# A change to a kernel

A Trainium2 kernel in raw Bass. Each change is traced through the code before it is run; then its result is given, and at the end why.

## The inputs

From the reference program:

~~~python
D_MODEL = 1024
BATCH = 1
SEQ = 512
DEPTH = 1
N_META = 16
BLOCK_Q = 128
A_HEADS = 8
A_HEAD_DIM = 64
A_WIDTH = A_HEADS * A_HEAD_DIM
IDX_HEADS = 8
IDX_DIM = 64
TOPK_MAX = 256
B_HEADS = 8
B_NOPE = 64
B_ROPE = 32
B_V = 64
B_WIDTH = B_HEADS * B_V
Q_LORA = 256
KV_LORA = 128
ROPE_THETA = 10000.0
REL_BUCKETS = 32
REL_MAX_DIST = 128
D_MIX = A_WIDTH + B_WIDTH
IN_SPLITS = (
    A_WIDTH,
    A_WIDTH,
    A_WIDTH,
    A_WIDTH,
    IDX_HEADS * IDX_DIM,
    IDX_DIM,
    IDX_HEADS,
    Q_LORA,
    KV_LORA,
    B_ROPE,
    B_WIDTH,
)
D_IN = sum(IN_SPLITS)
IN_OFFSETS = tuple(int(v) for v in np.cumsum(IN_SPLITS)[:-1])
ALPHA = (2.0 * DEPTH) ** 0.25
BETA = (8.0 * DEPTH) ** -0.25
LN_EPS = 1e-5
RMS_EPS = 1e-6
NEG = float(np.finfo(np.float32).min)
kernel_name = "hymba_dsa_mla_deepnorm"
_drawn_inputs = setup_inputs
def setup_inputs(seed: int = 0) -> dict:
    key = jax.random.key(seed)
    ks = jax.random.split(key, 16)
    f32 = jnp.float32
    nrm = lambda k, shape: jax.random.normal(k, shape, dtype=f32)
    return {
        "x": nrm(ks[0], (BATCH, SEQ, D_MODEL)),
        "meta_tokens": nrm(ks[1], (N_META, D_MODEL)),
        "ln_emb_g": 1.0 + 0.02 * nrm(ks[2], (D_MODEL,)),
        "ln_emb_b": 0.02 * nrm(ks[3], (D_MODEL,)),
        "w_in": nrm(ks[4], (DEPTH, D_MODEL, D_IN)) * D_MODEL ** -0.5,
        "w_uq": nrm(ks[5], (DEPTH, Q_LORA, B_HEADS * (B_NOPE + B_ROPE))) * Q_LORA ** -0.5,
        "q_norm_g": 1.0 + 0.02 * nrm(ks[6], (DEPTH, Q_LORA)),
        "w_ukv": nrm(ks[7], (DEPTH, KV_LORA, B_HEADS * (B_NOPE + B_V))) * KV_LORA ** -0.5,
        "kv_norm_g": 1.0 + 0.02 * nrm(ks[8], (DEPTH, KV_LORA)),
        "rel_bias": 0.2 * nrm(ks[9], (REL_BUCKETS, A_HEADS)),
        "w_out": nrm(ks[10], (DEPTH, D_MIX, D_MODEL)) * (D_MIX ** -0.5) * BETA,
        "ln_post_g": 1.0 + 0.02 * nrm(ks[11], (DEPTH, D_MODEL)),
        "ln_post_b": 0.02 * nrm(ks[12], (DEPTH, D_MODEL)),
    }
def setup_inputs(seed=0):
    import zlib
    import numpy as np
    out = dict(_drawn_inputs(seed))
    spreads = {}
    factors = {'ln_emb_g': 2.732,
     'ln_emb_b': 2.824,
     'q_norm_g': 8.0,
     'kv_norm_g': 8.0,
     'rel_bias': 8.0,
     'ln_post_g': 2.829,
     'ln_post_b': 2.887}
    for name, (base, spread) in spreads.items():
        noise = np.random.default_rng([zlib.crc32(name.encode()), seed]).standard_normal(out[name].shape)
        drawn = base * np.exp(spread * noise) if base else spread * noise
        out[name] = __import__('jax').numpy.asarray(drawn.astype(out[name].dtype))
    for name, factor in factors.items():
        out[name] = (out[name] * factor).astype(out[name].dtype)
    return out
~~~

## The kernel

This version passes the check below. Parts that the changes do not touch are left out, as marked.

~~~python
import math
from contextlib import ExitStack
import concourse.bass as bass
import concourse.mybir as mybir
import numpy as np
F32 = mybir.dt.float32
F32R = mybir.dt.float32r
BF16 = mybir.dt.bfloat16
ALU = mybir.AluOpType
ACT = mybir.ActivationFunctionType
AX_X = mybir.AxisListType.X
P = 128
D = 1024
DC = D // P
META = 16
NQ = 512
T = META + NQ
QT = NQ // P
TILES = [(4, META), (0, P), (1, P), (2, P), (3, P)]
CUT = (512, 512, 512, 320)
HIGH_BY_DVE = (2, 4, 6)
HEADS = 8
HD = 64
PAIRS = HEADS // 2
ROPE = 32
QL = 256
KVL = 128
TOPK = 128
PICKED = TOPK - META
ROUNDS = PICKED // 8
BUCKETS = 32
ALPHA = 2.0 ** 0.25
LN_EPS = 1e-5
RMS_EPS = 1e-6
SCALE_A = HD ** -0.5
SCALE_B = (HD + ROPE) ** -0.5
SCALE_W = HEADS ** -0.5
MASKED = -float(2.0 ** 100)
FUTURE = -1e38
TAKEN = -3.4e38
QA, KA, VA, GA, QI, KI, WI, CQ, CKV, KPE, GB = 0, 512, 1024, 1536, 2048, 2560, 2624, 2632, 2888, 3016, 3048
CHUNKS = [(128 * j, min(128, T - 128 * j)) for j in range(5)]
NK = [META + 128 * (i + 1) for i in range(QT)]
POFF = [0, 144, 416, 816]
PW = 1344
SOFF = [800, 0, 1024, 272]
UNITS = [[3, 1, 0], [2]]
CO = [0, 512, 912, 1184, 1328]
IOFF = [896, 1024, 512, 0]
IW = 1280
VECW = 656
RING = 4
RAW = 3
BLOCKS = ([("cq", 0), ("cq", 1), ("ckv", 0), ("kpe", 0), ("ki", 0)] + [("qi", p) for p in range(PAIRS)]
          + [("gate", c) for c in range(DC)] + [("uqpe", 0), ("uv", 0), ("uqk", 1)])
BLOCKS += [("va", 0), ("va", 1), ("va", 2), ("va", 3), ("uqk", 3)]
for _p in range(PAIRS):
    BLOCKS += [("qa", _p), ("ka", _p)]
BLOCKS += [("out", g) for g in range(8)]
WIDE = {("cq", 0), ("ckv", 0), ("va", 0), ("va", 2)}
EXTRA = [("out", 4), ("out", 5)]
NB = {b: n for n, b in enumerate(BLOCKS)}
UP = [(("uv", 0), 4), (("uqk", 1), 0), (("uqk", 1), 3), (("uqk", 3), 0)]
SLOT, PREV = [], []
_pos, _owner = 0, {}
for _b in BLOCKS:
    if _b in WIDE and _pos % 2:
        _pos += 1
    if _b in EXTRA:
        SLOT.append(RING + EXTRA.index(_b))
        PREV.append(None)
        continue
    SLOT.append(_pos % RING)
    PREV.append(_owner.get(_pos % RING))
    _owner[_pos % RING] = len(SLOT) - 1
    _pos += 1
LOW_BY_DVE = [n >= NB["qa", 1] and b not in (("out", 1), ("out", 3)) for n, b in enumerate(BLOCKS)]
def last_reader(b):
    kind, n = BLOCKS[b]
    return {"cq": ("cq", 0, 4), "ckv": ("ckv", 0, 4), "kpe": ("ckv", 0, 4), "ki": ("ki", 0, 1),
            "uqpe": ("qpe", 1, 1), "uv": ("kn", 0, 1), "uqk": ("kn", 2 if n == 1 else 3, 1), "va": ("va", n // 2, 4),
            "ka": ("ka", n, 1), "out": ("out", n, 3)}.get(kind, (kind, n, 0))
def schedule():
    order, loaded = [], [0]
    def need(block, extra=0):
        while loaded[0] < len(BLOCKS) and (loaded[0] <= NB[block] or extra):
            prev = PREV[loaded[0]]
            if (prev is not None and ("J",) + last_reader(prev) not in order
                    or BLOCKS[loaded[0]] in EXTRA and ("S", 2 * HEADS - 1) not in order):
                assert loaded[0] > NB[block], (block, BLOCKS[prev])
                break
            extra -= loaded[0] > NB[block]
            order.append(("W", loaded[0]))
            loaded[0] += 1
    def job(kind, n=0, m=0, extra=1):
        block = {"cq": ("cq", 1), "ckv": ("kpe", 0), "ki": ("ki", 0), "qpe": ("uqpe", 0), "uv": ("uv", 0),
                 "qn": UP[n % PAIRS][0], "kn": UP[n % PAIRS][0], "va": ("va", 2 * n + 1)}.get(kind, (kind, n))
        need(block)
        order.append(("J", kind, n, m))
        need(block, extra)
    for t in range(5):
        job("cq", 0, t)
    for t in range(5):
        job("ckv", 0, t)
    order.append(("RMS",))
    job("ki", 0, 0)
    job("ki", 0, 1)
    job("qi", 0)
    job("qi", 1)
    order.append(("LOW", 0))
    job("gate", 0)
    order.append(("LOW", 1))
    rounds = list(range(ROUNDS))
    for h in range(HEADS):
        order.append(("I", h))
        if h in (2, 4):
            job("gate", h // 2)
        if h in (1, 3):
            job("qi", h // 2 + 2)
        if h % 2:
            order.append(("RES", h // 2))
    for c in range(3, DC):
        job("gate", c)
        order.append(("TOPK", rounds.pop(0)))
        if c % 2:
            order.append(("TOPK", rounds.pop(0)))
    for g in range(2):
        job("qpe", g, 0)
        job("qpe", g, 1)
    order.append(("TOPK", rounds.pop(0)))
    for t in range(5):
        job("uv", 0, t)
    order.append(("ZERO",))
    job("qn", 0)
    job("kn", 0, 0)
    job("kn", 0, 1)
    va = [(g, t) for g in range(2) for t in range(5)]
    outs = [(g, t) for g in range(4) for t in range(QT)]
    for g in range(2 * HEADS):
        p = (g % HEADS) // 2
        more = p + 1 < PAIRS
        if g < HEADS:
            jobs = [("va", *va.pop(0)) for _ in range((2, 1, 1, 1, 2, 1, 2, 0)[g])]
            if g % 2 and more:
                jobs = [("qn", p + 1)] + jobs + [("kn", p + 1, 0), ("kn", p + 1, 1)]
            if g == HEADS - 1:
                jobs = [("qa", 0), ("ka", 0, 0), ("ka", 0, 1)]
        elif more:
            jobs = [("ka", p + 1, 0), ("ka", p + 1, 1)] if g % 2 else [("qa", p + 1)]
        else:
            jobs = [("out", *outs.pop(0)) for _ in range(6)]
        order += [("S", g), ("X", g)]
        values = [("PV", g - 2)] if g >= 2 else []
        if g < HEADS - 1:
            order += [("R", g)]
            if g == 0:
                order.append(("TOPK", rounds.pop(0)))
            if jobs[0][0] == "qn":
                job(*jobs.pop(0), extra=0)
            order += values
        elif not more:
            order += values
            job(*jobs.pop(0), extra=0)
# ... lines 164 to 168 left out
        for j in jobs:
            job(*j, extra=int(j[0] == "out"))
        if HEADS - 1 <= g and more:
            order += values
        if g:
            order.append(("TP", g - 1))
        need(BLOCKS[0], 2)
        if g < HEADS and rounds:
            order.append(("TOPK", rounds.pop(0)))
        if g == HEADS - 3:
            assert not rounds
            order.append(("MASK",))
        if g == 2 * HEADS - 3:
# ... lines 182 to 201 left out
ORDER = schedule()
JOBS = [s[1:] for s in ORDER if s[0] == "J"]
NJ = {j: n for n, j in enumerate(JOBS)}
EMPTY = {"cq": (1, 0), "ckv": (1, 0), "ki": (2, 2), "qi": (2, 2), "gate": (1, 0), "qpe": (0, 1), "uv": (1, 0),
         "qn": (1, 1), "kn": (1, 1), "va": (1, 0), "qa": (2, 2), "ka": (4, 4), "out": (0, 1)}
BY_ACT, BY_DVE = [0], [0]
for _j in JOBS:
    BY_ACT.append(BY_ACT[-1] + EMPTY[_j[0]][0])
    BY_DVE.append(BY_DVE[-1] + EMPTY[_j[0]][1])
BLOCK_OF = {"cq": lambda n, m: [("cq", 0), ("cq", 1)], "ckv": lambda n, m: [("ckv", 0), ("kpe", 0)],
# ... lines 212 to 214 left out
MIXED = [s[1] for s in ORDER if s[0] == "MIX"]
LAST_JOB = [NJ[last_reader(_b)] for _b in range(len(BLOCKS))]
LAST_IN_JOB = max(n for n, j in enumerate(JOBS) if j[0] != "out")
TOPK_OPS = 2 * QT
def build(nc, x, meta, ln_emb_g, ln_emb_b, rel_bias, ln_post_g, ln_post_b, weights, gains, onehot, cos_t,
          sin_t, out):
    bias_dram = nc.dram_tensor("bias_by_distance", (HEADS, P, VECW), F32, kind="Internal").ap()
    ctx = ExitStack()
    with ctx:
        def sb(name, shape, dt=F32, into=None):
            return (into or ctx).enter_context(nc.sbuf_tensor(name, shape, dt))
        def sem(name):
            return ctx.enter_context(nc.semaphore(name))
# ... lines 228 to 290 left out
        ps_s = ctx.enter_context(nc.psum_tensor("ps_s", [P, 1536], F32))
        ps_t = ctx.enter_context(nc.psum_tensor("ps_t", [P, 1024], F32))
        ps_o = ctx.enter_context(nc.psum_tensor("ps_o", [P, 512], F32))
        ps_j = ctx.enter_context(nc.psum_tensor("ps_j", [P, 2, 512], F32))
# ... lines 295 to 326 left out
        job_mm = sem("job_mm")
        job_act = sem("job_act")
        job_dve = sem("job_dve")
        rope_t = sem("rope_t")
# ... lines 331 to 358 left out
        def hbank(c):
            return (ps_s[:, 512:1024], ps_o[:, :], ps_t[:, 512:1024], ps_j[:, 1, :])[c % 4]
        def lbank(k):
            return (ps_s if k % 2 == 0 else ps_t)[:, 0:T]
        def cells(buf, b):
            kind = BLOCKS[b][0]
            rows = {"uv": 7, "uqk": 6 if BLOCKS[b][1] == 1 else 3}.get(kind, DC)
            cols = {"kpe": 72, "ki": HD}.get(kind, P)
            return buf[:, 0:rows, 0:cols]
        def raw_of(b):
            return cells(raw[:, b % RAW, :, :], b)
        def ring_of(high, b):
            buf, slot = (wh if high else wl), SLOT[b]
            if slot >= RING:
                buf, slot = (wxh if high else wxl), slot - RING
            return cells(buf[:, :, slot * P:slot * P + P], b)
        def low_made(eng, b):
            eng.wait_ge(w_low, LOW_BY_DVE[:b + 1].count(False))
            if any(LOW_BY_DVE[:b + 1]):
                eng.wait_ge(w_low_dve, LOW_BY_DVE[:b + 1].count(True))
        def slot_free(eng, b):
            if PREV[b] is not None:
                eng.wait_ge(job_mm, LAST_JOB[PREV[b]] + 1)
            if SLOT[b] >= RING:
                eng.wait_ge(s_neg, 4 * HEADS)
        def low_part(eng, b, done):
            eng.wait_ge(w_high, b + 1)
            slot_free(eng, b)
            eng.tensor_tensor(ring_of(False, b), raw_of(b), ring_of(True, b).bitcast(F32),
                              ALU.subtract).then_inc(done, 1)
        def high_part(act, b):
            act.wait_ge(raw_in[b % RAW], 16 * (b // RAW + 1))
            slot_free(act, b)
            act.activation(ring_of(True, b), raw_of(b), ACT.Copy).then_inc(w_high, 1)
        def q_free(act, kind, n):
            if kind == "qi" and n >= 2:
                act.wait_ge(i_mm, 3 * (2 * n - 2))
            if kind == "qa":
                act.wait_ge(i_mm, 3 * HEADS)
                if n >= 2:
                    act.wait_ge(s_mm, 2 * (HEADS + 2 * n - 2))
        def k_free(act, n):
            if n:
                act.wait_ge(s_mm, 2 * (HEADS + 2 * n))
            else:
                act.wait_ge(s_mm, 2 * HEADS)
                act.wait_ge(job_mm, NJ["kn", PAIRS - 1, 1] + 1)
                act.wait_ge(rope_t, 2)
                act.wait_ge(low_dve, 5)
                act.wait_ge(qpe_in, 32 * PAIRS)
        block = ctx.enter_context(nc.Block())
        @block.sync
        def _(sp):
# ... lines 412 to 416 left out
            sp.dma_start(oh_sb, onehot).then_inc(oh_in, 16)
            for b in range(len(BLOCKS)):
                if b >= RAW:
                    low_made(sp, b - RAW)
# ... lines 421 to 440 left out
        def _(pool):
# ... lines 442 to 455 left out
            for stage, *arg in ORDER:
                if stage == "W":
                    if not LOW_BY_DVE[arg[0]]:
                        low_part(pool, arg[0], w_low)
                elif stage == "RES":
# ... lines 461 to 470 left out
                elif stage == "R":
                    g = arg[0]
                    k = g % 2
                    for n, i in enumerate(UNITS[0] + UNITS[1]):
                        a = pr[:, k, POFF[i]:POFF[i] + NK[i]]
                        if n in (0, 3):
# ... lines 477 to 487 left out
        def _(act):
            def spread_bias(h):
                src = bass.AP(bias_dram.tensor, h * P * VECW, [[VECW - 1, P], [1, T]])
                act.dma_start(bias[:, h, :], src).then_inc(bias_in[h], 16)
# ... lines 492 to 504 left out
            for c in range(DC):
# ... lines 506 to 508 left out
                act.activation(tmp[:, c % 2, :], hbank(c), ACT.Identity, bias=bcol[:, c:c + 1],
                               scale=gcol[:, c:c + 1]).then_inc(h_aff, 1)
                if c not in HIGH_BY_DVE:
                    act.wait_ge(h_aff, c + 1)
                    act.activation(hh[:, c, META:T], tmp[:, c % 2, :], ACT.Copy).then_inc(h_high_act, 1)
# ... lines 514 to 520 left out
            for stage, *arg in ORDER:
# ... lines 522 to 524 left out
                elif stage == "J":
# ... lines 526 to 530 left out
                    if kind == "cq":
                        r = CHUNKS[m][1]
                        act.activation(low[0:r, m, 0:QL], bank[0:r, 0:QL], ACT.Copy).then_inc(job_act, 1)
                    elif kind == "ckv":
                        r = CHUNKS[m][1]
                        act.activation(low[0:r, m, QL:QL + 200], bank[0:r, 0:200], ACT.Copy).then_inc(job_act, 1)
                    elif kind == "ki":
                        for v in range(2):
                            act.activation(ki[HD * v:HD * v + HD, v, 264 * m:264 * m + 264], bank[0:HD, 0:264],
                                           ACT.Copy).then_inc(job_act, 1)
                    elif kind in ("qi", "qa"):
                        q_free(act, kind, n)
                        for e in range(2):
                            act.activation(qs[0:HD, n % 2, e, :], bank[HD * e:HD * e + HD, :], ACT.Copy,
                                           scale=SCALE_A).then_inc(job_act, 1)
                    elif kind == "gate":
                        if n == 0:
                            act.wait_ge(vec_out, 16)
                        act.activation(mix[:, n, :], bank, ACT.Silu).then_inc(job_act, 1)
                    elif kind == "uv":
                        r = CHUNKS[m][1]
                        act.activation(v_b[0:r, m, :], bank[0:r, :], ACT.Copy).then_inc(job_act, 1)
                    elif kind == "qn":
                        act.wait_ge(rope_t, n // 2 + 1)
                        if n:
                            act.wait_ge(s_mm, 4 * n)
                        for e in range(2):
                            r = 32 * ((2 * n + e) % 4)
                            act.dma_start(q_b[HD:HD + 32, e, :], qpe[r:r + 32, n // 2, :]).then_inc(qpe_in, 16)
                        act.activation(q_b[0:HD, 0, :], bank[0:HD, :], ACT.Copy).then_inc(job_act, 1)
                    elif kind == "kn":
                        if n:
                            act.wait_ge(s_mm, 4 * n)
                        act.activation(k_b[0:HD, 0, 264 * m:264 * m + 264], bank[0:HD, 0:264],
                                       ACT.Copy).then_inc(job_act, 1)
                    elif kind == "va":
                        r = CHUNKS[m][1]
                        if n == 0 and m == 0:
                            act.wait_ge(i_mm, 3 * HEADS)
                            act.wait_ge(i_add, 4)
                        act.activation(v_a[0:r, m, 256 * n:256 * n + 256], bank[0:r, 0:256],
                                       ACT.Copy).then_inc(job_act, 1)
                    elif kind == "ka":
                        k_free(act, n)
                        for e in range(2):
                            for v in range(2):
                                act.activation(ks[HD * v:HD * v + HD, e, v, 264 * m:264 * m + 264],
                                               bank[HD * e:HD * e + HD, 0:264], ACT.Copy).then_inc(job_act, 1)
                elif stage == "BIAS":
                    act.wait_ge(vec_out, 16)
# ... lines 581 to 586 left out
                elif stage == "RMS":
                    act.wait_ge(ssq, 10)
                    for k, n in enumerate((QL, KVL)):
                        act.activation(rq[:, k, :], sq[:, k, :], ACT.Sqrt, bias=eps_rms[:, 0:1],
                                       scale=1.0 / n).then_inc(root, 1)
# ... lines 592 to 605 left out
                elif stage == "I":
                    h = arg[0]
                    for u in range(3):
                        act.wait_ge(i_mm, 3 * h + u + 1)
                        if h >= 2:
                            act.wait_ge(i_add, 4 * (h - 1))
                        elif h == 0 and u == 0:
                            act.wait_ge(low_t, 4)
                        w = (512, 512, 256)[u]
                        act.activation(pr[:, h % 2, 512 * u:512 * u + w], ps_s[:, 512 * u:512 * u + w],
                                       ACT.Relu).then_inc(i_relu, 1)
                elif stage == "X":
                    g = arg[0]
                    k = g % 2
                    if HEADS <= g < 2 * HEADS - 1:
                        spread_bias(g - HEADS + 1)
                    for n, i in enumerate(UNITS[0] + UNITS[1]):
                        act.wait_ge(s_neg, 2 * g + (1 if n < 3 else 2))
                        if n == 0 and 2 <= g <= HEADS:
                            act.wait_ge(t_mm, 3 * (g - 1))
                        if n == 0 and g >= 2:
                            act.wait_ge(r_done, 2 * (g - 1))
                        if n == 0 and g < 2:
                            act.wait_ge(i_add, 4 * HEADS)
                        dst = pr[:, k, POFF[i]:POFF[i] + NK[i]]
# ... lines 631 to 643 left out
                    act.activation(pt[:, k, CO[3] + META:CO[3] + META + P], ps_t[:, 256:384],
                                   ACT.Copy).then_inc(t_act, 1)
                elif stage == "MIX":
                    c = arg[0]
                    act.wait_ge(o_mix, PAIRS + 1 + c if c < 4 else c - 3)
                    act.wait_ge(job_mm, LAST_IN_JOB + 1)
                    act.activation(hh[:, c, 0:NQ], mix[:, c, :], ACT.Copy).then_inc(mix_h, 1)
                elif stage == "LNB":
                    t = arg[0]
                    act.wait_ge(stats, 5 + t + 1)
                    act.activation(rstd[:, t:t + 1], mv[:, t, 1:2], ACT.Sqrt, bias=eps_ln[:, 0:1]).then_inc(root, 1)
                    act.wait_ge(shift, 10 + 2 * t + 2)
                    for a, b in ((0, CUT[t]), (CUT[t], D)):
                        y = res[:, t, a:b]
                        act.activation(y, y, ACT.Identity, bias=nmr[:, t:t + 1],
                                       scale=rstd[:, t:t + 1]).then_inc(xn_done, 1)
        @block.vector
        def _(dve):
            dve.memset(eps_ln[:, :], LN_EPS).then_inc(eps, 1)
            dve.memset(eps_rms[:, :], RMS_EPS).then_inc(eps, 1)
            dve.wait_ge(eps, 2)
            for n in range(6):
                if n < 5:
                    t, r = TILES[n]
                    src = x_meta if t == 4 else res[:, t, :]
                    dve.wait_ge(x_in[t], 16)
                    dve.bn_stats(st[0:r, t, 0, :], src[0:r, 0:512]).then_inc(bn_s, 1)
                    dve.bn_stats(st[0:r, t, 1, :], src[0:r, 512:1024]).then_inc(bn_s, 1)
                if n:
                    u, q = TILES[n - 1]
                    dve.wait_ge(root, n)
                    dve.reciprocal(rstd[0:q, u:u + 1], rstd[0:q, u:u + 1]).then_inc(shift, 1)
                if n < 5:
                    dve.wait_ge(bn_s, 2 * n + 2)
                    dve.bn_aggr(mv[0:r, t, :], st[0:r, t, :, :].rearrange("p a b -> p (a b)")).then_inc(stats, 1)
                if n:
                    dve.wait_ge(shift, 2 * n - 1)
                    dve.scalar_tensor_tensor(out=nmr[0:q, u:u + 1], in0=mv[0:q, u, 0:1], scalar=-1.0,
                                             in1=rstd[0:q, u:u + 1], op0=ALU.mult, op1=ALU.mult).then_inc(shift, 1)
            mt = iw[:, 1024:1024 + P].rearrange("p (c n) -> p c n", c=DC)
            pm = ps_t[:, 0:P].rearrange("p (c n) -> p c n", c=DC)
            dve.wait_ge(par_in, 32)
            dve.wait_ge(x_t, 1)
            dve.tensor_tensor(mt, pm, gcol[:, :].unsqueeze(2).broadcast_to((P, DC, META)), ALU.mult).then_inc(meta_s, 1)
            dve.wait_ge(meta_s, 1)
            dve.tensor_tensor(mt, mt, bcol[:, :].unsqueeze(2).broadcast_to((P, DC, META)), ALU.add).then_inc(meta_s, 1)
            dve.wait_ge(meta_s, 2)
            dve.tensor_copy(hh[:, :, 0:META], mt).then_inc(meta_s, 1)
            dve.wait_ge(meta_s, 3)
            dve.tensor_tensor(hl[:, :, 0:META], mt, hh[:, :, 0:META].bitcast(F32), ALU.subtract).then_inc(meta_s, 1)
            for c in range(DC):
                if c in HIGH_BY_DVE:
                    dve.wait_ge(h_aff, c + 1)
                    dve.tensor_copy(hh[:, c, META:T], tmp[:, c % 2, :]).then_inc(h_high, 1)
                    dve.wait_ge(h_high, len([d for d in HIGH_BY_DVE if d <= c]))
                else:
                    dve.wait_ge(h_high_act, c + 1 - len([d for d in HIGH_BY_DVE if d <= c]))
                dve.tensor_tensor(hl[:, c, META:T], tmp[:, c % 2, :], hh[:, c, META:T].bitcast(F32),
                                  ALU.subtract).then_inc(h_low, 1)
            for stage, *arg in ORDER:
                if stage == "W":
                    if LOW_BY_DVE[arg[0]]:
                        low_part(dve, arg[0], w_low_dve)
                elif stage == "J":
                    kind, n, m = arg
                    j = NJ[kind, n, m]
                    bank = ps_j[:, j % 2, :]
                    if EMPTY[kind][1]:
                        dve.wait_ge(job_mm, j + 1)
                    if kind in ("cq", "ckv"):
                        r, k, w = CHUNKS[m][1], int(kind == "ckv"), (KVL if kind == "ckv" else QL)
                        a = low[0:r, m, QL * k:QL * k + w]
                        dve.wait_ge(job_act, BY_ACT[j + 1])
                        if kind == "cq" and m == 0:
                            dve.wait_ge(made, 6)
                        if k or m:
                            dve.wait_ge(ssq, 5 * k + m)
                        dve.tensor_tensor_reduce(tmp[0:r, 1, 0:w], a, a, 1.0, 0.0, ALU.mult, ALU.add,
                                                 sq[0:r, k, m:m + 1]).then_inc(ssq, 1)
                    elif kind == "ki":
                        dve.wait_ge(job_act, BY_ACT[j + 1])
                        s = slice(264 * m, 264 * m + 264)
                        for v in range(2):
                            dve.tensor_tensor(ki[HD - HD * v:P - HD * v, v, s], bank[0:HD, 0:264],
                                              ki[HD * v:HD * v + HD, v, s].bitcast(F32),
                                              ALU.subtract).then_inc(job_dve, 1)
                    elif kind in ("qi", "qa"):
                        dve.wait_ge(job_act, BY_ACT[j + 1])
                        for e in range(2):
                            dve.scalar_tensor_tensor(out=qs[HD:P, n % 2, e, :], in0=bank[HD * e:HD * e + HD, :],
                                                     scalar=SCALE_A, in1=qs[0:HD, n % 2, e, :].bitcast(F32),
                                                     op0=ALU.mult, op1=ALU.subtract).then_inc(job_dve, 1)
                    elif kind == "qpe":
                        tab = sin_sb if m else cos_sb
                        dve.wait_ge(tab_in, 32)
                        if n and not m:
                            dve.wait_ge(rope_t, n)
                        dve.tensor_tensor(tmp[:, m, :], bank, tab[:, META:T], ALU.mult).then_inc(job_dve, 1)
                        if m:
                            dve.wait_ge(job_dve, BY_DVE[j + 1])
                            dve.tensor_tensor(qpe[:, n, :], tmp[:, 0, :], tmp[:, 1, :], ALU.add).then_inc(rope_t, 1)
                    elif kind == "qn":
                        if n:
                            dve.wait_ge(s_mm, 4 * n)
                        dve.tensor_copy(q_b[0:HD, 1, :], bank[HD:P, :]).then_inc(job_dve, 1)
                    elif kind == "kn":
                        if n:
                            dve.wait_ge(s_mm, 4 * n)
                        dve.tensor_copy(k_b[0:HD, 1, 264 * m:264 * m + 264], bank[HD:P, 0:264]).then_inc(job_dve, 1)
                    elif kind == "ka":
                        dve.wait_ge(job_act, BY_ACT[j + 1])
                        s = slice(264 * m, 264 * m + 264)
                        for e in range(2):
                            for v in range(2):
                                dve.tensor_tensor(ks[HD - HD * v:P - HD * v, e, v, s],
                                                  bank[HD * e:HD * e + HD, 0:264],
                                                  ks[HD * v:HD * v + HD, e, v, s].bitcast(F32),
                                                  ALU.subtract).then_inc(job_dve, 1)
                    elif kind == "out":
                        y = res[:, m, 256 * (n % 4):256 * (n % 4) + 256]
                        if n == 0:
                            dve.wait_ge(res_done, 2 * m + 2)
                        if n < 4:
                            dve.scalar_tensor_tensor(out=y, in0=y, scalar=ALPHA, in1=bank[:, 0:256], op0=ALU.mult,
                                                     op1=ALU.add).then_inc(job_dve, 1)
                        else:
                            dve.wait_ge(job_dve, BY_DVE[NJ["out", n - 4, m] + 1])
                            dve.tensor_tensor(y, y, bank[:, 0:256], ALU.add).then_inc(job_dve, 1)
                elif stage == "RMS":
                    dve.wait_ge(root, 7)
                    dve.reciprocal(rq[:, :, :], rq[:, :, :]).then_inc(ssq, 1)
                    dve.wait_ge(ssq, 11)
                    for t, (_, r) in enumerate(CHUNKS):
                        for k, (a, b) in enumerate([(0, QL), (QL, QL + KVL)]):
                            dve.tensor_scalar(low[0:r, t, a:b], low[0:r, t, a:b], rq[0:r, k, t:t + 1], None,
                                              ALU.mult).then_inc(ssq, 1)
                elif stage == "LOW":
                    for c in range(2) if arg[0] == 0 else ():
                        dve.wait_ge(low_act, c + 1)
                        dve.scalar_tensor_tensor(out=cql[:, c, :], in0=lbank(c)[:, META:T], scalar=qg[:, c:c + 1],
                                                 in1=cqh[:, c, :].bitcast(F32), op0=ALU.mult,
                                                 op1=ALU.subtract).then_inc(low_dve, 1)
                    if arg[0] == 0:
                        continue
                    dve.wait_ge(low_act, 3)
                    dve.scalar_tensor_tensor(out=ckl[:, :], in0=lbank(2), scalar=kvg[:, 0:1],
                                             in1=ckh[:, :].bitcast(F32), op0=ALU.mult,
                                             op1=ALU.subtract).then_inc(low_dve, 1)
                    dve.wait_ge(low_act, 4)
                    dve.wait_ge(tab_in, 32)
                    dve.tensor_tensor(k_b[64:96, 0, :], lbank(3)[0:32, :], cos_sb[0:32, :], ALU.mult).then_inc(kp, 1)
                    dve.tensor_tensor(k_b[64:96, 1, :], lbank(3)[32:64, :], sin_sb[32:64, :],
                                      ALU.mult).then_inc(low_dve, 1)
                    dve.wait_ge(kp, 1)
                    dve.wait_ge(low_dve, 4)
                    dve.tensor_tensor(k_b[64:96, 0, :], k_b[64:96, 0, :], k_b[64:96, 1, :], ALU.add).then_inc(kp, 1)
                    dve.wait_ge(kp, 2)
                    dve.tensor_copy(k_b[64:96, 1, :], k_b[64:96, 0, :]).then_inc(low_dve, 1)
                elif stage == "I":
                    h = arg[0]
                    if h == 0:
                        dve.wait_ge(wi_cp, 1)
                        dve.wait_ge(made, 10)
                        dve.wait_ge(vec_mm, 2)
                    for n, (i, u) in enumerate([(3, 0), (2, 1), (0, 1), (1, 2)]):
                        s = slice(IOFF[i], IOFF[i] + P * (i + 1))
                        dve.wait_ge(i_relu, 3 * h + u + 1)
                        if h:
                            dve.wait_ge(i_add, 4 * (h - 1) + n + 1)
                        dve.scalar_tensor_tensor(out=iw[:, s], in0=pr[:, h % 2, s], scalar=wi[:, i, h:h + 1],
                                                 in1=iw[:, s] if h else ci[:, NQ - P * (i + 1):NQ],
                                                 op0=ALU.mult, op1=ALU.add).then_inc(i_add, 1)
                elif stage == "TOPK":
                    r = arg[0]
                    if r == 0:
                        dve.wait_ge(i_add, 4 * HEADS)
                    for i in range(QT):
                        if r:
                            dve.wait_ge(topk, TOPK_OPS * (r - 1) + QT + i + 1)
                        dve.max(top8[:, i, :], iw[:, IOFF[i]:IOFF[i] + P * (i + 1)]).then_inc(topk, 1)
                    for i in range(QT):
                        a = iw[:, IOFF[i]:IOFF[i] + P * (i + 1)]
                        dve.wait_ge(topk, TOPK_OPS * r + i + 1)
                        dve.match_replace(out=a, in_to_replace=top8[:, i, :], in_values=a,
                                          imm_value=TAKEN).then_inc(topk, 1)
                elif stage == "MASK":
                    dve.wait_ge(topk, TOPK_OPS * ROUNDS)
                    for i in range(QT):
                        dve.tensor_scalar(mask[:, POFF[i] + META:POFF[i] + NK[i]],
                                          iw[:, IOFF[i]:IOFF[i] + P * (i + 1)], TAKEN, MASKED, ALU.is_gt,
                                          ALU.mult).then_inc(masked, 1)
                    dve.wait_ge(masked, QT)
                    dve.tensor_tensor(mask[:, 0:144], mask[:, 0:144], causal[:, :], ALU.add).then_inc(masked, 1)
                elif stage == "S":
                    g = arg[0]
# ... lines 839 to 845 left out
                    n = 0
                    for u, tiles in enumerate(UNITS):
                        dve.wait_ge(s_mm, 2 * g + u + 1)
                        n0 = n
# ... lines 850 to 862 left out
                elif stage == "R":
                    g = arg[0]
                    k = g % 2
                    if g >= 2:
                        dve.wait_ge(scaled, 4 * (g - 1))
                    for u, (a, b) in enumerate([(0, 3), (3, 4)]):
                        dve.wait_ge(e_done, 4 * g + b)
                        dve.reciprocal(rden[:, k, a:b], den[:, k, a:b]).then_inc(r_done, 1)
                elif stage == "TP":
# ... lines 872 to 882 left out
                    last.then_inc(t_dve, 1)
                elif stage == "PV" and arg[0] % 2:
                    g = arg[0]
                    c = (g // 2 + 4) % 8
                    dve.wait_ge(o_mm, g + 1)
                    dve.wait_ge(job_act, BY_ACT[NJ["gate", c, 0] + 1])
                    dve.tensor_tensor(mix[:, c, :], ps_o[:, :], mix[:, c, :], ALU.mult).then_inc(o_mix, 1)
                elif stage == "MIX":
# ... lines 891 to 918 left out
        def _(pe):
# ... lines 920 to 926 left out
            pe.wait_ge(par_in, 32)
            for n, (a, b) in enumerate([(0, 512), (512, VECW)]):
                pe.matmul(ps_s[0:HEADS, 1024 * n:1024 * n + b - a], rb[:, :], oh_sb[:, a:b], start=True,
                          stop=True).then_inc(vec_mm, 1)
# ... lines 931 to 939 left out
            def passes(dst, weights, states, rows, flip=False, ready=None, part=(True, True)):
                (wa, wb), (ha, hb) = weights, states
                n, count = 0, 3 * len(rows)
                for r in rows:
                    if ready:
                        ready(r)
                    for w, h in ((wa, ha), (wa, hb), (wb, ha)):
                        a, b = (h(r), w(r)) if flip else (w(r), h(r))
                        last = pe.matmul(dst, a, b, start=n == 0 and part[0], stop=n == count - 1 and part[1])
                        n += 1
                return last
            def both(high, low_, f):
                return (lambda r: f(high, r)), (lambda r: f(low_, r))
            def output_part(n, m, start, end):
                high, low_, s = wh, wl, SLOT[NB["out", n]] * P
                if s >= RING * P:
                    high, low_, s = wxh, wxl, s - RING * P
                base = 4 if n < 4 else 0
                def ready(i):
                    pe.wait_ge(mix_h, MIXED.index(base + i) + 1)
                    pe.wait_ge(mix_l, MIXED.index(base + i) + 1)
                dst = ps_j[:, NJ["out", n, m] % 2, 0:256].rearrange("p (a n) -> p a n", a=2)
                return passes(dst, both(high, low_, lambda x, i: x[:, 2 * i:2 * i + 2, s:s + P]),
                              both(hh, hl, lambda x, i: x[:, base + i, m * P:m * P + P]), range(start, end),
                              flip=True, ready=ready if n in (0, 4, 5) and m == 0 else None, part=(start == 0, end == 4))
            for stage, *arg in ORDER:
                if stage == "EARLY":
                    n = 4 + arg[0]
                    j = NJ["out", n, 0]
                    pe.wait_ge(w_high, NB["out", n] + 1)
                    low_made(pe, NB["out", n])
                    pe.wait_ge(job_act, BY_ACT[j - 1])
                    pe.wait_ge(job_dve, BY_DVE[j - 1])
                    output_part(n, 0, 0, 3)
                elif stage == "J":
                    kind, n, m = arg
                    j = NJ[kind, n, m]
                    bank = ps_j[:, j % 2, :]
                    b = max(NB[x] for x in BLOCK_OF.get(kind, lambda n, m, k=kind: [(k, n)])(n, m))
                    first = min(NB[x] for x in BLOCK_OF.get(kind, lambda n, m, k=kind: [(k, n)])(n, m))
                    pe.wait_ge(w_high, b + 1)
                    low_made(pe, b)
                    if j >= 2:
                        pe.wait_ge(job_act, BY_ACT[j - 1])
                        if BY_DVE[j - 1]:
                            pe.wait_ge(job_dve, BY_DVE[j - 1])
                    s = SLOT[first] * P
                    if kind in ("cq", "ckv", "va", "out"):
                        w = {"cq": QL, "ckv": 200, "va": 256, "out": 256}[kind]
                        if kind == "out":
                            early = n in (4, 5) and m == 0
                            last = output_part(n, m, 3 if early else 0, 4)
                        else:
                            t0, r = CHUNKS[m]
                            last = passes(bank[0:r, 0:w], both(wh, wl, lambda x, c: x[:, c, s:s + w]),
                                          both(hh, hl, lambda x, c: x[:, c, t0:t0 + r]), range(DC), flip=True,
                                          ready=(lambda c: pe.wait_ge(h_low, c + 1)) if j == 0 else None)
                    elif kind in ("qi", "qa", "gate"):
                        last = passes(bank, both(wh, wl, lambda x, c: x[:, c, s:s + P]),
                                      both(hh, hl, lambda x, c: x[:, c, META:T]), range(DC))
# ... lines 1000 to 1003 left out
                    elif kind in ("qpe", "qn"):
                        if kind == "qpe" and n == 0 and m == 0:
                            pe.wait_ge(low_act, 2)
                            pe.wait_ge(low_dve, 2)
# ... lines 1008 to 1022 left out
                elif stage == "LOW":
                    pe.wait_ge(ssq, 21)
                    pe.wait_ge(vec_cp, 2)
                    for k in (2 * arg[0], 2 * arg[0] + 1):
                        a, b = [(0, P), (P, QL), (QL, QL + KVL), (QL + KVL, 456)][k]
                        if k >= 2:
                            pe.wait_ge(low_act, k - 1)
                            pe.wait_ge(low_dve, k - 1)
                        for t, (t0, r) in enumerate(CHUNKS):
                            last = pe.transpose(lbank(k)[0:b - a, t0:t0 + r], low[0:r, t, a:b], ident[0:r, 0:r])
                        last.then_inc(low_t, 1)
# ... lines 1034 to 1040 left out
                elif stage == "I":
                    h = arg[0]
                    if h == 0:
                        n = NJ["ki", 0, 1] + 1
                        pe.wait_ge(job_act, BY_ACT[n])
                        pe.wait_ge(job_dve, BY_DVE[n])
                        pe.wait_ge(low_act, 3)
                        pe.wait_ge(low_dve, 3)
                    if h % 2 == 0:
                        n = NJ["qi", h // 2, 0] + 1
                        pe.wait_ge(job_act, BY_ACT[n])
                        pe.wait_ge(job_dve, BY_DVE[n])
                    for u, tiles in enumerate([[3], [2, 0], [1]]):
                        if h:
                            pe.wait_ge(i_relu, 3 * (h - 1) + u + 1)
# ... lines 1056 to 1062 left out
                elif stage == "S":
                    g = arg[0]
                    e = g % 2
                    p = (g % HEADS) // 2
                    if g < HEADS and e == 0:
                        n = NJ["kn", p, 1] + 1
                        pe.wait_ge(job_act, BY_ACT[n])
                        pe.wait_ge(job_dve, BY_DVE[n])
                        pe.wait_ge(qpe_in, 32 * (p + 1))
                        if p == 0:
                            pe.wait_ge(low_dve, 5)
                    if g >= HEADS and e == 0:
                        n = max(NJ["ka", p, 1], NJ["qa", p, 0]) + 1
                        pe.wait_ge(job_act, BY_ACT[n])
                        pe.wait_ge(job_dve, BY_DVE[n])
                        if p == 0:
                            pe.wait_ge(masked, QT + 1)
                    for u, tiles in enumerate(UNITS):
                        if g == 0:
                            pe.wait_ge(i_relu, 3 * HEADS)
# ... lines 1083 to 1104 left out
                elif stage == "TP":
# ... lines 1106 to 1126 left out
                    pe.wait_ge(t_act, 2 * g + 1)
                    for n, (i, j) in enumerate([(2, 2), (3, 2), (3, 3)]):
                        a = POFF[i] + P * j
                        last = pe.transpose(ps_t[:, n * P:(n + 1) * P], src[:, a:a + P], ident[:, :])
                    last.then_inc(t_mm, 1)
                elif stage == "PV":
# ... lines 1133 to 1135 left out
                    if g == 0:
                        pe.wait_ge(wi_cp, 1)
                        pe.wait_ge(job_act, BY_ACT[NJ["uv", 0, 4] + 1])
                    if g == HEADS:
                        pe.wait_ge(job_act, BY_ACT[NJ["va", 1, 4] + 1])
                    if e == 0 and g:
                        pe.wait_ge(o_mix, g // 2)
                    pe.wait_ge(t_act, 2 * g + 2)
                    pe.wait_ge(t_dve, g + 1)
                    for j, (t0, r) in enumerate(CHUNKS):
                        q0 = max(0, P * j - META)
                        last = pe.matmul(ps_o[HD * e:HD * e + HD, q0:NQ], v[0:r, j, HD * h:HD * h + HD],
                                         pt[0:r, k, CO[j]:CO[j] + NQ - q0], start=j == 0, stop=j == 4)
                    last.then_inc(o_mm, 1)
def weight_blocks(w_in, w_uq, w_ukv, w_out):
    got = np.zeros((len(BLOCKS), P, DC, P), np.float32)
    win = w_in[0].reshape(DC, P, -1).transpose(1, 0, 2)
    wout = w_out[0].reshape(DC, P, -1).transpose(1, 0, 2)
    wuq = w_uq[0].reshape(2, P, HEADS, HD + ROPE).transpose(1, 0, 2, 3)
    wukv = w_ukv[0].reshape(P, HEADS, 2 * HD)
    swap = [*range(ROPE // 2, ROPE), *range(ROPE // 2)]
    for b, (kind, n) in enumerate(BLOCKS):
        if kind == "kpe":
            got[b, :, :, 0:32] = win[:, :, KPE:KPE + 32]
# ... lines 1160 to 1166 left out
        elif kind in ("uv", "uqk"):
            if kind == "uv":
                got[b, :, 0:4] = wukv[:, :, HD:].reshape(P, 4, P)
            for p, (block, row) in enumerate(UP):
                if block == (kind, n):
                    got[b, :, row:row + 2] = wuq[:, :, 2 * p:2 * p + 2, 0:HD].reshape(P, 2, P)
# ... lines 1173 to 1178 left out
        else:
            first = {"cq": CQ + n * P, "ckv": CKV, "qi": QI + n * P, "va": VA + n * P, "qa": QA + n * P,
                     "ka": KA + n * P, "gate": (GA if n < 4 else GB) + (n % 4) * P}[kind]
            got[b] = win[:, :, first:first + P]
    return got
def tables():
    half = BUCKETS // 2
    k = np.arange(VECW)
    dist = np.maximum(np.where(k <= T, NK[-1] - P - k, NK[-1] - P + VECW - k), 0)
    far = half + (np.log(np.maximum(dist, 1).astype(np.float32) / np.float32(half))
                  / np.float32(math.log(128 / half)) * np.float32(BUCKETS - half)).astype(np.int32)
    bucket = np.where(dist < half, dist, np.minimum(far, BUCKETS - 1))
    onehot = (np.arange(BUCKETS)[:, None] == bucket[None, :]).astype(np.float32)
    freq = np.float32(10000.0) ** (-np.arange(0, ROPE, 2, dtype=np.float32) / np.float32(ROPE))
    ang = np.arange(T, dtype=np.float32)[None, :] * freq.astype(np.float32)[:, None]
    cos, sin = np.cos(ang), np.sin(ang)
    return onehot, np.tile(np.concatenate([cos, cos]), (4, 1)), np.tile(np.concatenate([-sin, sin]), (4, 1))
NAMES = ["x", "meta_tokens", "ln_emb_g", "ln_emb_b", "rel_bias", "ln_post_g", "ln_post_b"]
def kernel(**inputs):
# ... lines 1198 to 1207 left out
    args = [nc.dram_tensor(n, a.shape, mybir.dt.from_np(a.dtype), kind="ExternalInput").ap()
            for n, a in arrays.items()]
    out = nc.dram_tensor("out", (1, NQ, D), F32, kind="ExternalOutput").ap()
# ... lines 1211 to 1214 left out
~~~

## The check

Each version is built for the chip and then run in the instruction-level simulator with its race detector on. The run must end, and the outputs must be finite and agree with the reference within bounds. A version can fail by a data race, a semaphore race, a deadlock, NaN or inf, wrong values, a read of memory that it has not written, or a refusal by the build. The simulator fills memory that was never written with NaN and refuses most reads of bytes that still belong to an earlier tile.

## Change 1, to the kernel above

~~~diff
--- before.py
+++ after.py
@@ -74,7 +74,7 @@
     PREV.append(_owner.get(_pos % RING))
     _owner[_pos % RING] = len(SLOT) - 1
     _pos += 1
-LOW_BY_DVE = [n >= NB["qa", 1] and b not in (("out", 1), ("out", 3)) for n, b in enumerate(BLOCKS)]
+LOW_BY_DVE = [b in (("out", 0), ("out", 2), ("out", 4)) for b in BLOCKS]
 def last_reader(b):
     kind, n = BLOCKS[b]
     return {"cq": ("cq", 0, 4), "ckv": ("ckv", 0, 4), "kpe": ("ckv", 0, 4), "ki": ("ki", 0, 1),
@@ -721,15 +721,15 @@
                         dve.tensor_tensor_reduce(tmp[0:r, 1, 0:w], a, a, 1.0, 0.0, ALU.mult, ALU.add,
                                                  sq[0:r, k, m:m + 1]).then_inc(ssq, 1)
                     elif kind == "ki":
-                        dve.wait_ge(job_act, BY_ACT[j + 1])
                         s = slice(264 * m, 264 * m + 264)
                         for v in range(2):
+                            dve.wait_ge(job_act, BY_ACT[j] + v + 1)
                             dve.tensor_tensor(ki[HD - HD * v:P - HD * v, v, s], bank[0:HD, 0:264],
                                               ki[HD * v:HD * v + HD, v, s].bitcast(F32),
                                               ALU.subtract).then_inc(job_dve, 1)
                     elif kind in ("qi", "qa"):
-                        dve.wait_ge(job_act, BY_ACT[j + 1])
                         for e in range(2):
+                            dve.wait_ge(job_act, BY_ACT[j] + e + 1)
                             dve.scalar_tensor_tensor(out=qs[HD:P, n % 2, e, :], in0=bank[HD * e:HD * e + HD, :],
                                                      scalar=SCALE_A, in1=qs[0:HD, n % 2, e, :].bitcast(F32),
                                                      op0=ALU.mult, op1=ALU.subtract).then_inc(job_dve, 1)
@@ -751,10 +751,10 @@
                             dve.wait_ge(s_mm, 4 * n)
                         dve.tensor_copy(k_b[0:HD, 1, 264 * m:264 * m + 264], bank[HD:P, 0:264]).then_inc(job_dve, 1)
                     elif kind == "ka":
-                        dve.wait_ge(job_act, BY_ACT[j + 1])
                         s = slice(264 * m, 264 * m + 264)
                         for e in range(2):
                             for v in range(2):
+                                dve.wait_ge(job_act, BY_ACT[j] + 2 * e + v + 1)
                                 dve.tensor_tensor(ks[HD - HD * v:P - HD * v, e, v, s],
                                                   bank[HD * e:HD * e + HD, 0:264],
                                                   ks[HD * v:HD * v + HD, e, v, s].bitcast(F32),
~~~

### Trace

1. The hunks.
- Hunk 1: `LOW_BY_DVE` becomes true only for out0, out2, out4. It moves `low_part` (reads `raw`, `wh`; writes `wl`/`wxl`) between VectorE and GpSimd and alters the counts of `w_low` and `w_low_dve`.
- Hunk 2 (ki): the wait on `job_act` moves into the loop as `BY_ACT[j] + v + 1`; touches bank `ps_j[:, j % 2, :]` and `ki`.
- Hunk 3 (qi, qa): wait `BY_ACT[j] + e + 1`; touches `ps_j` and `qs`.
- Hunk 4 (ka): wait `BY_ACT[j] + 2 * e + v + 1`; touches `ps_j` and `ks`.

2. Hunk 1, counts. qa1, ka1, qa2, ka2, qa3, ka3, out5, out6 and out7 move to GpSimd; out0, out2, out4 stay on VectorE. `low_made` derives both thresholds from the same list (`count(False)`, `count(True)`), and both "W" branches test that list, so increments and waits agree. The operands `raw`, `wh`, `wl` are SBUF and `tensor_tensor` subtract already runs there for earlier blocks; no PSUM operand reaches GpSimd.

3. Hunk 1, ordering. `low_part` carries its own waits, `w_high >= b + 1` and `slot_free`, on either engine. Can GpSimd block in a cycle? Each wait names a producer no later in `ORDER`: `need` appends ("W", b) only after the previous owner's last reader job is in the order. Did VectorE's program order protect a write into `wl`? Its readers are PE matmuls, covered by `job_mm >= LAST_JOB[PREV[b]] + 1`. out5 has slot 5, so `s_neg >= 32` still guards `wxl`. The rest of the GpSimd "R" stage is left out; the printed lines show no cycle.

4. Hunk 2, numbers. Jobs 0-4 are cq, 5-9 ckv, one `job_act` each, so `BY_ACT[10] = 10`. ki(0,0) is j=10, bank `ps_j[:, 0, :]`, one 2 KiB bank. ScalarE copy v=0 reads `bank[0:HD, 0:264]`, writes `ki[0:64, 0, 0:264]`, `job_act` 11; copy v=1 reads the same `bank[0:HD, 0:264]`, writes `ki[64:128, 1, 0:264]`, `job_act` 12. Before, VectorE waited for 12. Now v=0 waits for 11, v=1 for 12. For j=11 (bank 1): 13, 14.

5. ki in SBUF. VectorE v=0 reads `ki[0:64, 0]` (written at 11) and writes `ki[64:128, 0]`; ScalarE v=1 writes `ki[64:128, 1]`, different bytes. VectorE v=1 reads `ki[64:128, 1]` after 12. Every SBUF read follows its writer.

6. ki in PSUM. Is VectorE's v=0 read of `bank[0:64, 0:264]` ordered against ScalarE's v=1 read of the same region? VectorE starts at `job_act >= 11`. ScalarE's v=1 copy has no wait before it and starts right behind v=0. Nothing orders the two: same bank, quadrants 0 and 1, two engines. The Trainium skill, "PSUM — Partial Sum Buffer", states that two different engines on one bank × 32-partition quadrant at once raise `PSUM_COLLISION`, a ScalarE read against a VectorE read included, with colliding reads mostly returning wrong data. This is an unordered bank conflict at j=10, repeated at j=11.

7. How the unchanged code treats shared banks. For qn and kn ScalarE reads `bank[0:HD]` and VectorE `bank[HD:P]` with no mutual wait: quadrants 0-1 against 2-3, which that page allows. Wherever both engines read the same quadrants of a `ps_j` bank, the old `BY_ACT[j + 1]` wait let ScalarE finish first. That wait was the guard that hunk 2 removes.

8. Hunk 3. qi0 is j=12, `BY_ACT[12] = 14`; waits 15 and 16. VectorE e=0 reads `bank[0:64]` while ScalarE e=1 reads `bank[64:128]`: different quadrants. SBUF: VectorE writes `qs[64:128, 0, 0]`, ScalarE `qs[0:64, 0, 1]`, disjoint. `q_free` precedes ScalarE e=0, so VectorE still inherits it through the count. Clean at quadrant granularity.

9. Hunk 4. With B = `BY_ACT[j]`, ScalarE copies (0,0), (0,1), (1,0), (1,1) give B+1..B+4. VectorE (0,0) waits B+1 and reads `bank[0:64, 0:264]` while ScalarE (0,1) reads it; VectorE (1,0) waits B+3 and reads `bank[64:128]` while ScalarE (1,1) reads it. The same conflict, in all eight ka jobs. `k_free` is inherited via B+1; the `ks` bytes read are each covered by their count.

10. Semaphores. `job_act` is incremented only by ScalarE activations, on a strict FIFO queue, so each threshold names one copy. PE's bank reuse still waits on `BY_ACT[j - 1]` and `BY_DVE[j - 1]`.

11. Weighing. Hunks 1 and 3 close. Hunks 2 and 4 leave ScalarE and VectorE reads unordered on one bank × quadrant on every schedule; the first is ki(0,0) on `ps_j[:, 0, :]`. The accesses are read against read, so a detector tracking only writes would let the version pass; the check counts bank conflicts as races, so the forecast is a data race at the ki job.

Verdict before the run: it fails with a data race (chance of passing: 25 in 100).

### Result

The version failed with a data race.

~~~text
PsumBankConflict: PSUM bank conflict (core 0): DVE READ(ps_j) and the earlier Activation READ(ps_j) both use PSUM bank 6, partitions 0-31, and nothing orders them: the earlier instruction is Activation instruction #46 and engine DVE is only synchronized with Activation instructions through #45.
Prior Instruction I-545 : ACT Activation out=[dt.float32r@ki_set+68112:[[1056, 64], [1, 264]]] in=[dt.float32@ps_j_set:[[1024, 64], [1, 264]], 0, 1, 0] func=ActivationFunctionType.Copy  update:S[job_act]++1
Current Instruction I-1339 : DVE TensorTensor wait:S[job_act]>=11 out=[dt.float32r@ki_set+67584:[[1056, 64], [1, 264]]] in=[dt.float32@ps_j_set:[[1024, 64], [1, 264]], dt.float32@ki_set:[[1056, 64], [1, 264]]] op=AluOpType.subtract  update:S[job_dve]++1
~~~

## Trying a fix

Step 6 found this fault: `job_act` 11 follows only the first ki copy, while Activation instruction #46, I-545, the second copy, reads the same `ps_j` bank 6, partitions 0-31. Step 9 names the same slip in ka. Each subtract needs both copies of its bank half finished.

~~~diff
--- before.py
+++ after.py
@@ -724,5 +724,5 @@
                         s = slice(264 * m, 264 * m + 264)
                         for v in range(2):
-                            dve.wait_ge(job_act, BY_ACT[j] + v + 1)
+                            dve.wait_ge(job_act, BY_ACT[j + 1])
                             dve.tensor_tensor(ki[HD - HD * v:P - HD * v, v, s], bank[0:HD, 0:264],
                                               ki[HD * v:HD * v + HD, v, s].bitcast(F32),
@@ -755,5 +755,5 @@
                         for e in range(2):
                             for v in range(2):
-                                dve.wait_ge(job_act, BY_ACT[j] + 2 * e + v + 1)
+                                dve.wait_ge(job_act, BY_ACT[j] + 2 * e + 2)
                                 dve.tensor_tensor(ks[HD - HD * v:P - HD * v, e, v, s],
                                                   bank[HD * e:HD * e + HD, 0:264],
~~~

For ki both subtracts now wait for 12, then 14. For ka, e=0 waits for two copies and e=1 for four, so any overlap is between quadrants 0-1 and 2-3, as in qn. Every count is reached without VectorE, so no cycle arises. The remaining risks are the conflict rule being stricter than a quadrant in qi, qa or ka, and a hidden fault from moving `low_part` to GpSimd beside left-out lines. Both look small. Chance of passing: 88 in 100.

The patched version passed the check.

The passing run shows that the two edited waits leave nothing the detector reports; the version was not run on a chip. The patch cures the fault and gives up the ki overlap and, in ka, the overlap within each half. Neither the ka edit nor hunk 1 was tested alone. "Every count is reached without VectorE" is false: ScalarE's `k_free` waits for `low_dve` and `rope_t`, which earlier VectorE instructions raise.

## Why change 1 failed

The deciding rule comes from the Trainium skill, "PSUM — Partial Sum Buffer": two engines may not use one bank × 32-partition quadrant at once, even when both only read. Before the change, `dve.wait_ge(job_act, BY_ACT[j + 1])` protected these reads. On a chip the harm comes when the reads overlap: that page reports `PSUM_COLLISION` and mostly wrong data for colliding readers (not run).

The trace in hindsight. The forecast was right, and steps 6 and 7 decided it. The result settles step 11's doubt: read against read counts as a conflict. The patched version keeps the `LOW_BY_DVE` and qi/qa edits, which supports steps 2, 3 and 8 for the simulator only. Step 9's second fault, in ka, was mended together with the first; its failing alone is not run. Step 3's no-cycle argument rested partly on left-out GpSimd and `schedule` lines, and step 4's thresholds assumed that the left-out head of ScalarE's "J" branch adds no `job_act` increment. The threshold 11 is itself computed from `BY_ACT`, so it proves nothing; the message bears the assumption out by saying that this wait synchronizes VectorE only through the Activation instruction just before the conflicting one, which in the printed loop is the v=0 copy.

To carry over. When a wait on another engine's counter is split into per-instruction thresholds, check that each of the producer's remaining instructions that touches a PSUM bank × quadrant of the released instruction, reads included, is ordered against it by something else, as PE's waits order the next use of a `ps_j` bank. Covering the SBUF bytes read is not enough.
